# A change to a kernel

A Trainium2 kernel in raw Bass. Each change is traced through the code before it is run; then its result is given, and at the end why.

## The inputs

From the reference program:

~~~python
D_MODEL = 1024
BATCH = 1
SEQ = 512
DEPTH = 2
HEAD_DIM = 64
H_A = D_MODEL // HEAD_DIM
KV_A = 4
G_A = H_A // KV_A
WINDOW_A = 128
BLOCK_A = 128
H_B = D_MODEL // HEAD_DIM
DILATED_GROUPS = ((128, 1), (512, 4), (2048, 16))
N_GROUPS_B = len(DILATED_GROUPS)
BLOCK_B = 64
D_FF = -(-8 * D_MODEL // (3 * 256)) * 256
RMS_EPS = 1e-6
NEG = -1e30
DEPTH_2 = 1
CTX_LEN = 256
GRID_W = 64
H_M = 8
D_HM = 64
W_M = H_M * D_HM
H_R = 8
D_HR = 64
W_R = H_R * D_HR
MIX_W = W_M + W_R
W_LORA = 64
A_LORA = 64
G_LORA = 128
CONV_K = 3
CONV_CH = 2 * W_M + 3 * W_R
SECTION_WIDTHS = (W_M, W_M, W_R, W_R, W_R, W_M, W_M, 4 * H_M, W_LORA, W_LORA, A_LORA, G_LORA)
IN_COLS = sum(SECTION_WIDTHS)
SPLIT_POINTS = tuple(int(v) for v in np.cumsum(SECTION_WIDTHS)[:-1])
CHUNK = 64
N_GROUPS = 4
E_PER_GROUP = 8
N_EXPERTS = N_GROUPS * E_PER_GROUP
TOP_K_IN_GROUP = 2
D_EXPERT = 512
MOE_BLOCK = 256
ALPHA = (2.0 * DEPTH_2) ** 0.25
BETA = (8.0 * DEPTH_2) ** -0.25
DECAY_SCALE = math.exp(-0.5)
def setup_inputs(seed=0):
    out = dict(first_inputs(seed))
    for name, value in second_inputs(seed + 1).items():
        if name != "x":
            out[name + "_2"] = value
    return out
def setup_inputs(seed=0):
    import zlib
    import numpy as np
    out = dict(_drawn_inputs(seed))
    spreads = {}
    factors = {'norm_mix': 3.337,
     'sink_a': 21.344,
     'ctx_2': 3.955,
     'c_ctx_2': 3.542,
     'm_bias_i_2': 14.157,
     'm_bias_f_2': 2.698,
     'm_norm_w_2': 4.641,
     'r_kk_2': 138.409,
     'r_ka_2': 3.158,
     'r_norm_w_2': 4.119,
     'r_norm_b_2': 19.394,
     'ln2_b_2': 2.823,
     'rt_g_b_2': 19.681,
     'rt_e_b_2': 14.563}
    for name, (base, spread) in spreads.items():
        noise = np.random.default_rng([zlib.crc32(name.encode()), seed]).standard_normal(out[name].shape)
        drawn = base * np.exp(spread * noise) if base else spread * noise
        out[name] = jnp.asarray(drawn.astype(out[name].dtype))
    for name, factor in factors.items():
        out[name] = (out[name] * factor).astype(out[name].dtype)
    return out
~~~

## The kernel

This version passes the check below. Parts that the changes do not touch are left out, as marked.

~~~python
from contextlib import ExitStack
import numpy as np
import concourse.bass as bass
from concourse import mybir
F32 = mybir.dt.float32
F32R = mybir.dt.float32r
U32 = mybir.dt.uint32
FLAG = mybir.dt.bfloat16
ALU = mybir.AluOpType
ACT = mybir.ActivationFunctionType
AX = mybir.AxisListType
P = 128
# ... lines 13 to 15 left out
TT = T // P
DH = 64
# ... lines 18 to 22 left out
RING = 4
# ... lines 24 to 32 left out
class Weights:
# ... lines 34 to 36 left out
        self.at, self.split, self.whole_units = 0, 0, 0
# ... lines 38 to 71 left out
    def feed(self, sp, units, ahead=RING, first=0, rounds=0, between=None):
# ... lines 73 to 77 left out
        last = max(0, min(units - RING + ahead, self.units - RING - self.at))
        whole = last // RING
        if between is not None:
# ... lines 81 to 89 left out
        for i in range(max(first, whole * RING), last):
# ... lines 91 to 103 left out
class Core:
    def __init__(self, nc):
        self.nc, self.retired = nc, []
    def semaphores(self, name, names):
        fresh = [self.nc.alloc_semaphore(f"{name}_{n}") for n in names]
# ... lines 109 to 112 left out
class Normed:
    NAMES = ("h_hi_ready", "h_lo_ready", "summed", "mean_ready", "root_ready", "rstd_ready", "turned", "columns_ready")
# ... lines 115 to 119 left out
    def use(self, semaphores):
        n = len(self.NAMES)
        (self.h_hi_ready, self.h_lo_ready, self.summed, self.mean_ready, self.root_ready, self.rstd_ready, self.turned,
# ... lines 123 to 153 left out
    def take_columns(self, dve):
        dve.wait_ge(self.turned, 1)
# ... lines 156 to 166 left out
    def turn(self, pe):
# ... lines 168 to 172 left out
        m.then_inc(self.turned, 1)
# ... lines 174 to 190 left out
def ffn_stage(nc, c, w, h, x, gain, name, next_gain=None, ahead=1, rows=()):
    with ExitStack() as ctx:
# ... lines 193 to 196 left out
        normed, squares_of = Normed(ctx, nc, c, x, h, gain, name), sb("squares", [P, 2, T])
        zsum = sb("zsum", [P, T]) if next_gain is not None else None
# ... lines 199 to 203 left out
        bank = c.bank
        units = U_GATE_UP + U_DOWN
        with nc.Block() as block:
# ... lines 207 to 221 left out
            def _(pe):
                def gate_up(first, j, i):
                    unit = w.parts(pe, j, first + i)
                    if first + i >= 2:
                        pe.wait_ge(whole_ready, j * RING + (first + i - 1))
                    for half in range(2):
                        for k in range(DC):
                            b = (half * DC + k) * P
                            if first + i == 0 and half == 0:
# ... lines 231 to 239 left out
                for m_ in range(DC):
                    if m_ >= 2:
                        pe.wait_ge(added, m_ - 1)
                    for k in range(FC):
# ... lines 244 to 253 left out
                        elif k == FC - 1:
                            m.then_inc(down_done, 1)
                if next_gain is not None:
# ... lines 257 to 282 left out
            def _(dve):
# ... lines 284 to 296 left out
                for m_ in range(DC):
# ... lines 298 to 302 left out
                    if next_gain is not None:
# ... lines 304 to 374 left out
def out_stage(nc, c, w, o, parts, x, name, kept=None, context=None):
    BANKS = 7 if context else 8
    with ExitStack() as ctx:
# ... lines 378 to 380 left out
        bank = c.bank
        if context:
            context.use(more)
        with nc.Block() as block:
            @block.sync
            def _(sp):
                if kept is not None:
                    sp.wait_ge(o_ready, DC)
                    sp.dma_start(x[:, :, :], kept).then_inc(x_back, 16)
                if context:
                    w.feed(sp, U_OUT - 1)
                    context.store(sp)
                    w.feed(sp, U_OUT, first=U_OUT - 1)
# ... lines 394 to 437 left out
            def _(dve):
# ... lines 439 to 443 left out
                if kept is not None:
# ... lines 445 to 464 left out
    bank = c.bank
    with ExitStack() as ctx:
        normed = Normed(ctx, nc, c, x, h, gain, "proj_a", columns=1, fresh=True)
# ... lines 468 to 603 left out
def attention_stage(nc, c, w, items, name, sink, project=None, modulation=None):
    N = len(items)
    WIDE = max(i.keys for i in items)
    DEEP = 2 if WIDE <= T else 1
    LAG = 2
    SB = LAG + 1
    HALVES = range(2)
    with ExitStack() as ctx:
# ... lines 612 to 614 left out
        probT = sb("probT", [P, 2, WIDE])
        top, negtop, den, sunk, total, rden = (sb(n, [P, N, 2]) for n in ("top", "negtop", "den", "sunk", "total", "rden"))
        (scores_done, biased, negtop_ready, sink_shifted, prob_ready, sunk_ready, total_ready, rden_ready, prob_scaled,
         turned, probT_ready, out_done, out_copied, pair_chunk_done, pair_chunk_copied, *more) = c.semaphores(name, (
             "scores_done", "biased", "negtop_ready", "sink_shifted", "prob_ready", "sunk_ready", "total_ready",
             "rden_ready", "prob_scaled", "turned", "probT_ready", "out_done", "out_copied", "pair_chunk_done",
             "pair_chunk_copied") + (Modulation.NAMES if modulation else ()))
        if modulation:
            modulation.use(more)
            w.whole_units += U_ADA
        O = c.bank[6]
        per = project.chunks if project else 0
        pairs = project.pairs if project else 0
# ... lines 628 to 633 stand in the diff
            if half == 1 and i >= N - in_pair:
                return [c.bank[7], O[:, P:3 * P]]
            return [c.wide[2]]
        def PT_parts(i, half):
            at, parts = 0, []
            for place in PT(i, half):
                wide = min(place.shape[-1], items[i].keys - at)
# ... lines 641 to 643 left out
        def chunks_after(i):
            if not project or i >= N:
# ... lines 646 to 652 left out
        with nc.Block() as block:
# ... lines 654 to 657 left out
            if modulation:
# ... lines 659 to 667 left out
            def _(pe):
# ... lines 669 to 682 left out
                def transposes(i, half):
                    n = 2 * i + half
                    pe.wait_ge(prob_scaled, n + 1)
                    before = n - 2 if DEEP == 2 or i >= N - in_pair + 1 or len(PT(i, half)) == 2 else n - 1
                    if before >= 0:
                        pe.wait_ge(probT_ready, before + 1)
                    for place, at, wide in PT_parts(i, half):
                        if at and i >= 1:
                            pe.wait_ge(out_copied, i)
                        for t in range(wide // P):
                            m = pe.transpose(place[:, t * P:(t + 1) * P], prob[:, i % SB, half, at + t * P:at + (t + 1) * P], c.ident[:, :])
                    m.then_inc(turned, 1)
# ... lines 695 to 705 stand in the diff
                    pair_chunk(0, j)
                for i in range(N + LAG + 1):
                    chunks = chunks_after(i)
                    if i < N:
                        it = items[i]
                        if i >= DEEP:
                            pe.wait_ge(biased, 2 * (i - DEEP) + 2)
# ... lines 713 to 720 left out
                    if LAG + 1 <= i:
                        values(i - LAG - 1)
                    if modulation:
                        for n in modulation.units_at(i, N):
                            modulation.tensor(pe, n)
                    for chunk in chunks[-1:]:
                        pair_chunk(*chunk, range(DC // 2))
                    if LAG <= i < N + LAG:
                        transposes(i - LAG, 0)
                    for chunk in chunks[-1:]:
                        pair_chunk(*chunk, range(DC // 2, DC))
                    if LAG <= i < N + LAG:
                        transposes(i - LAG, 1)
                if modulation:
                    modulation.add_strips(pe)
            @block.vector
            def _(dve):
                def scale_of(i):
                    dve.wait_ge(prob_ready, 2 * i + 2)
                    if sink is not None:
# ... lines 741 to 743 left out
                    src = den if sink is None else total
                    dve.reciprocal(rden[:, i, :], src[:, i, :]).then_inc(rden_ready, 1)
                    dve.wait_ge(rden_ready, i + 1)
                    keys = items[i].keys
                    for half in HALVES:
                        dve.tensor_scalar(prob[:, i % SB, half, 0:keys], prob[:, i % SB, half, 0:keys], rden[:, i, half:half + 1], None,
# ... lines 750 to 756 stand in the diff
                    project.copy(dve, w, 0, j, pair_chunk_done, pair_chunk_copied)
                for i in range(N + LAG + 1):
                    if i < N:
                        it = items[i]
                        dve.wait_ge(scores_done, i + 1)
                        if i >= SB:
                            dve.wait_ge(turned, 2 * (i - SB) + 2)
                        for half in HALVES:
                            dve.tensor_tensor_reduce(prob[:, i % SB, half, 0:it.keys], S(i, half)[:, 0:it.keys], it.dist, -it.slopes[half],
                                                     -3e38, ALU.add, ALU.max, top[:, i, half:half + 1]).then_inc(biased, 1)
                        dve.wait_ge(biased, 2 * i + 2)
                        dve.tensor_scalar(negtop[:, i, :], top[:, i, :], -1.0, None, ALU.mult).then_inc(negtop_ready, 1)
                        if sink is not None:
                            at = it.heads[0]
                            dve.tensor_tensor(sunk[:, i, :], sink[:, at:it.heads[1] + 1:it.heads[1] - at], top[:, i, :],
                                              ALU.subtract).then_inc(sink_shifted, 1)
                    out_first = len(PT(i, 1)) == 2
                    if i >= LAG + 1 and out_first:
                        copy_out(i - LAG - 1)
                    if 0 <= i - LAG + 1 < N:
                        scale_of(i - LAG + 1)
                    for chunk in chunks_after(i)[:-1]:
                        project.copy(dve, w, *chunk, pair_chunk_done, pair_chunk_copied)
                    if i >= LAG + 1 and not out_first:
                        copy_out(i - LAG - 1)
                    for chunk in chunks_after(i)[-1:]:
                        project.copy(dve, w, *chunk, pair_chunk_done, pair_chunk_copied)
                    if i == N:
                        w.write_hi_by(dve, project.units if project else U_ADA)
                    if i == N + 1:
# ... lines 787 to 789 left out
                    if modulation:
                        for n in modulation.units_at(i, N):
                            if n % 2 == 1:
                                modulation.turn(dve, n // 2)
                if modulation:
                    modulation.finish(dve)
            @block.scalar
            def _(act):
                def write_due(due):
                    for n in due:
                        if n:
                            w.write_hi(act, 0, n)
                if modulation:
# ... lines 803 to 809 stand in the diff
                        for half in HALVES:
                            act.activation(prob[:, i % SB, half, 0:it.keys], prob[:, i % SB, half, 0:it.keys], ACT.Exp,
                                           bias=negtop[:, i, half:half + 1], accum_out=den[:, i, half:half + 1]).then_inc(prob_ready, 1)
# ... lines 813 to 818 stand in the diff
                    if i >= LAG:
                        if i - LAG >= 1:
                            act.wait_ge(out_done, i - LAG)
                        for half in HALVES:
                            act.wait_ge(turned, 2 * (i - LAG) + half + 1)
                            for place, at, wide in PT_parts(i - LAG, half):
                                copied = act.copy(probT[:, half, at:at + wide], place[:, 0:wide])
# ... lines 826 to 831 stand in the diff
def attention_a_items(q, k_, v, dist, o):
    items = []
    for m in range(DC):
        heads = [m // 4 * 8 + m % 4 + 4 * half for half in range(2)]
        kvs = [m // 4 * 2 + half for half in range(2)]
        rows = [slice(half * DH, (half + 1) * DH) for half in range(2)]
        for b in range(TT):
            first, last = max(0, b - 1), min(TT, b + 2)
            off = (first - b + 1) * P
            keys = (last - first) * P
            items.append(PairItem(heads, [slopes()[h] for h in heads], dist[:, off:off + keys],
                                  [[(half, slice(0, P), q[r, m, b * P:(b + 1) * P], k_[r, m // 4, first * P:last * P], 0) for half, r in enumerate(rows)]],
                                  [[(v[:, t, kv * DH:(kv + 1) * DH], t - first, 0, P) for kv in kvs] for t in range(first, last)],
                                  o[:, m, b * P:(b + 1) * P]))
    return items
# ... lines 847 to 850 left out
def attention_b_items(qk, v, dist, o):
    items = []
    for m in range(DC):
# ... lines 854 to 857 left out
        for r in range(TT):
# ... lines 859 to 866 left out
            items.append(PairItem(heads, [slopes()[h] for h in heads], dist[:, r, :], scores, values,
                                  o[:, m, :].rearrange("p (i r) -> p r i", r=4)[:, r, :]))
    return items
# ... lines 870 to 891 left out
        normed = Normed(ctx, nc, c, x, h, gain, "v_b", columns=2)
# ... lines 893 to 961 left out
MC = DM // P
NH = 8
CTX = 256
TA = CTX + T
TAT = TA // P
# ... lines 967 to 1067 left out
ORDER = ([0, 1, 2, 3, 4, 5], [1, 0, 5, 4, 3, 2])
# ... lines 1069 to 1071 left out
PROJECTED = [("mixed", 0), ("lw", 0), ("conv", 0), ("conv", 1)]
# ... lines 1073 to 1077 left out
    def step(ins, wait=True):
# ... lines 1079 to 1084 left out
GATE_NAMES = ("dve_step", "neg_ready", "exp_ready", "ln_ready", "pre_ready", "post_ready", "turned", "cleared")
class Gates:
# ... lines 1087 to 1093 left out
    def use(self, semaphores):
        (self.dve_step, self.neg_ready, self.exp_ready, self.ln_ready, self.pre_ready, self.post_ready, self.turned, self.cleared) = semaphores
# ... lines 1096 to 1127 left out
    def edges(self, dve):
# ... lines 1129 to 1132 left out
        for d in range(2):
            side = slice(SIDE[d], SIDE[d] + NH)
            last = self.m[side, ends[d]]
            self.step(dve.tensor_copy(small[side, 1, :], self.b[side, ends[d]]), False)
            if d == 0:
                self.step(dve.tensor_copy(small[side, 0, 1:TAT], last[:, 0:TAT - 1]), False)
            else:
                self.step(dve.tensor_copy(small[side, 0, 2:TAT - 1], last[:, 3:TAT]), False)
                self.step(dve.tensor_copy(small[side, 0, 0:1], last[:, 1:2]), False)
                self.step(dve.tensor_copy(small[side, 0, TAT - 1:TAT], last[:, 0:1]))
# ... lines 1143 to 1155 left out
    def exponents(self, act):
        act.wait_ge(self.pre_ready, 1)
        for x in (self.g.inter, self.reset, self.m):
            act.activation(x[0:GR, :], x[0:GR, :], ACT.Exp).then_inc(self.post_ready, 1)
    def tensor(self, pe, c):
        pe.wait_ge(self.post_ready, 3)
        pe.wait_ge(self.pre_ready, 1)
        for n in range(3 * TAT):
            a, t = n // TAT, n % TAT
            pe.matmul(c.bank[4 + n // 9][:, n % 9 * GR:(n % 9 + 1) * GR], self.g.rows[a][0:GR, t * P:(t + 1) * P],
                      c.ident[0:GR, 0:GR], start=True, stop=True).then_inc(self.turned, 1)
def project_in_stage(nc, c, w, h, u, pads, entry, gates, constants):
    items = PROJECTED
# ... lines 1169 to 1174 left out
    ends = [n % 2 == 1 or n + 1 == len(items) for n in range(len(items))]
# ... lines 1176 to 1189 left out
    with nc.Block() as block:
# ... lines 1191 to 1210 left out
        def _(pe):
# ... lines 1212 to 1227 left out
            for n, (kind, m) in enumerate(items):
# ... lines 1229 to 1241 left out
            pe.wait_ge(copied, len(items) - 1)
# ... lines 1243 to 1250 left out
            pe.wait_ge(copied, len(items))
            gates.tensor(pe, c)
        @block.scalar
        def _(act):
# ... lines 1255 to 1262 left out
            for n, (kind, m) in enumerate(items):
# ... lines 1264 to 1280 left out
                elif kind == "lw":
# ... lines 1282 to 1284 left out
                elif kind == "mixed":
# ... lines 1286 to 1288 left out
                    for dst, at in ((u.li, 0), (u.lf, 64)):
                        for side in SIDE:
                            to, of = slice(side, side + NH), slice(at + side, at + side + NH)
                            act.activation(dst[to, CTX:TA], lat(n)[of, :], ACT.Identity, bias=u.bias[of, :])
                            last = act.activation(dst[to, 0:CTX], con(n)[of, :], ACT.Identity, bias=u.bias[of, :])
                    last.then_inc(copied, 1)
                elif kind == "lg":
# ... lines 1296 to 1299 left out
            gates.exponents(act)
# ... lines 1301 to 1304 left out
        def _(dve):
            entry.vector(dve, w)
            following = 2
            for n, (kind, m) in enumerate(items):
# ... lines 1309 to 1386 left out
def mlstm_stage(nc, c, u, g, hsum):
    with ExitStack() as ctx:
# ... lines 1389 to 1409 left out
        with nc.Block() as block:
# ... lines 1411 to 1491 left out
            def _(dve):
# ... lines 1493 to 1518 left out
                for n, (d, p, t) in enumerate(steps):
# ... lines 1520 to 1534 left out
                    if following is not None:
# ... lines 1536 to 1566 left out
def rwkv_prepare_stage(nc, c, u, r, f, rates_of, mask_loads, ident, begun):
    N = 2 * MC
    RB = 2
    with ExitStack() as ctx:
# ... lines 1571 to 1586 left out
        (z_done, sg_ready, kap_ready, a_done, a_ready, grown_ready, rn_ready, heads_ready,
         spread, kh_ready, kmod_ready, rk_ready, minus_ready, bonus_done, bonus_ready, g_done, g_ready, turned, v_copied, rates_loaded, summed,
         edges_ready, exp_ready, m_done, masks_loaded, one_ka_ready, gain_step, edge_ready, gain_ready, lw_ready, blank_ready) = c.semaphores("rp", (
             "z_done", "sg_ready", "kap_ready", "a_done", "a_ready", "grown_ready",
             "rn_ready", "heads_ready", "spread", "kh_ready", "kmod_ready", "rk_ready", "minus_ready", "bonus_done", "bonus_ready", "g_done",
             "g_ready", "turned", "v_copied", "rates_loaded", "summed", "edges_ready", "exp_ready", "m_done",
# ... lines 1593 to 1604 left out
        with nc.Block() as block:
            @block.sync
            def _(sp):
# ... lines 1608 to 1611 left out
                for i, (m, d) in enumerate(order):
                    sp.wait_ge(m_done, i + 1)
                    first = ORDER[d][0]
                    if i == 1:
                        sp.wait_ge(g_done, MC)
                    sp.dma_start(f.first[d][:, m, :, :], out[:, d, first, :, :]).then_inc(f.first_here[d], 16)
                    if first > 0:
                        sp.dma_start(f.scratch[d, 0:first, :, m].rearrange("t p a x -> p t a x"), out[:, d, 0:first, :, :]).then_inc(f.stored[d], 16)
                    sp.dma_start(f.scratch[d, first + 1:TAT, :, m].rearrange("t p a x -> p t a x"), out[:, d, first + 1:TAT, :, :]).then_inc(f.stored[d], 16)
                sp.wait_ge(masks_loaded, 16 * len(mask_loads))
            @block.gpsimd
            def _(pool):
# ... lines 1624 to 1633 left out
                for d in range(2):
                    pool.wait_ge(edges_ready, N - 1 + d)
# ... lines 1636 to 1644 left out
                pool.wait_ge(turned, TAT)
# ... lines 1646 to 1649 left out
            def _(pe):
# ... lines 1651 to 1693 left out
                def turn(t):
# ... lines 1695 to 1700 left out
                    mm.then_inc(turned, 1)
# ... lines 1702 to 1736 left out
            def _(act):
# ... lines 1738 to 1744 left out
                def exponents(i):
                    m, d = order[i]
                    act.wait_ge(summed, i + 1)
                    if i >= RB:
                        act.wait_ge(m_done, i - RB + 1)
                    act.activation(halves(down[:, i % RB, :, own[d]]), sums(i)[:, :, :, 0:P], ACT.Exp, scale=-DECAY)
                    act.activation(halves(down[:, i % RB, :, P * d:P * d + 1]), sums(i)[:, :, :, P:P + 1], ACT.Exp, scale=DECAY)
                    act.copy(edges[:, d, :, m, :].rearrange("p e (h j) -> p e h j", h=2),
                             sums(i)[:, :, :, P:P + 2].rearrange("p h j e -> p e h j")).then_inc(edges_ready, 1)
                    act.activation(halves(tiles(up[:, i % RB, :])), sums(i)[:, :, :, 0:P], ACT.Exp, scale=DECAY).then_inc(exp_ready, 1)
# ... lines 1755 to 1757 left out
                def values(t):
                    act.wait_ge(turned, t + 1)
# ... lines 1760 to 1780 left out
                for i in range(N):
                    exponents(i)
# ... lines 1783 to 1841 left out
def rwkv_stage(nc, c, r, f, masks, hsum, mixed, mo, room):
    with ExitStack() as ctx:
        def sb(n, shape, dt=F32):
            return ctx.enter_context(nc.sbuf_tensor(f"rw_{n}", shape, dt))
        both = range(2)
# ... lines 1847 to 1851 left out
        def F(p, d):
            if p == 0:
                return f.first[d]
            return F0[:, p % 2, :, :, :] if d == 0 else (f.first[1], *F1)[p % 3]
# ... lines 1856 to 1859 left out
        S, S2 = [sb(f"S{d}", [P, MC, DH]) for d in both], [sb(f"S2{d}", [P, MC, DH]) for d in both]
        sq, st = base[0][:, :, :].rearrange("p h e -> p (h e)"), sb("st", [P, TT, 4, NH])
        names = ("loaded0", "loaded1", "au_done", "filled", "x_started", "pair_done", "pair_masked", "xt_started", "q_done", "q_ready",
                 "xx_done", "x_ready", "tm_done", "tm_copied", "base_done", "base_ready", "u_first_done", "u_first_moved",
                 "base_rest_done", "base_rest_ready", "u_done", "u_ready", "y_done", "y_added", "gain_done", "s2_ready", "s_ready", "baseT_done", "baseT_ready")
        fresh = c.semaphores("rw", [f"{n}{d}" for n in names for d in both] + ["norm_step", "var_ready", "root_ready", "normed", "turned", "mixed",
                                                                               "x_taken", "root_inverted"])
        loaded = fresh[0:2], fresh[2:4]
        (au_done, filled, x_started, pair_done, pair_masked, xt_started, q_done, q_ready, xx_done, x_ready,
         tm_done, tm_copied, base_done, base_ready, u_first_done, u_first_moved, base_rest_done, base_rest_ready, u_done, u_ready, y_done, y_added, gain_done, s2_ready,
         s_ready, baseT_done, baseT_ready) = [fresh[n:n + 2] for n in range(4, 2 * len(names), 2)]
        norm_step, var_ready, root_ready, normed, turned, mixed_ready, x_taken, root_inverted = fresh[2 * len(names):]
# ... lines 1872 to 1874 left out
        half = [slice(0, DH), slice(DH, P)]
# ... lines 1876 to 1890 left out
        with nc.Block() as block:
# ... lines 1892 to 1912 left out
            def _(pe):
                def starts(p, d):
# ... lines 1915 to 1918 left out
                    if p >= 2:
                        pe.wait_ge(s_ready[d], p)
                    elif p == 1:
# ... lines 1922 to 1987 left out
                def chain(p, d, part):
                    t = tile(p, d)
                    pairs_of_heads = [(m, [(a, half[a], slice((2 * m + a) * DH, (2 * m + a + 1) * DH)) for a in both]) for m in range(MC)]
                    if part == 0:
                        if p < TAT - 1:
                            pe.wait_ge(tm_copied[d], 2 * p + 1)
                        else:
                            pe.wait_ge(pair_masked[d], TAT * NH)
                        pe.wait_ge(s_ready[d], p + 1)
                        for m, heads in pairs_of_heads:
                            for a, rows, hs in heads:
                                pe.matmul(side[d][0][rows, m * P:(m + 1) * P], S[d][rows, m, :], F(p, d)[rows, m, 0, :], start=m == 0, stop=False)
                        for m, heads in pairs_of_heads:
                            for a, rows, hs in heads:
                                mm = pe.matmul(side[d][0][rows, m * P:(m + 1) * P], r.vtm[:, t, hs], G[1 - p % 2][:, d, 2 * m + a, 2 * P:3 * P], start=False, stop=m == MC - 1)
                        mm.then_inc(baseT_done[d], 1)
                    elif part == 1:
                        pe.wait_ge(baseT_ready[d], p + 1)
                        for m in range(MC):
                            for part in (source(d), 1 - source(d)):
                                mm = pe.matmul(side[d][1][half[part], m * P:(m + 1) * P], baseT[d][:, m, half[part]], c.ident[:, :],
                                               start=m == 0, stop=m == MC - 1 and part == source(d))
                        mm.then_inc(base_done[d], 1)
                    else:
                        pe.wait_ge(u_ready[d], 2 * p + 2)
                        if t >= 2:
                            for m, heads in pairs_of_heads:
                                for a, rows, hs in heads:
                                    pe.matmul(side[d][0][rows, m * P:(m + 1) * P], S[d][rows, m, :], F(p, d)[rows, m, 1, :], start=m == 0, stop=False)
                            for m, heads in pairs_of_heads:
                                for a, rows, hs in heads:
                                    pe.matmul(side[d][0][rows, m * P:(m + 1) * P], r.vtm[:, t, hs], G[1 - p % 2][:, d, 2 * m + a, 3 * P:4 * P], start=False, stop=False)
                                for a, rows, hs in heads:
                                    mm = pe.matmul(side[d][0][rows, m * P:(m + 1) * P], U[d][:, 2 * m + a, :], G[1 - p % 2][:, d, 2 * m + a, P:2 * P],
                                                   start=False, stop=m == MC - 1)
                            mm.then_inc(y_done[d], 1)
                        if p < TAT - 1:
                            for m, heads in pairs_of_heads:
                                ms = slice(m * DH, (m + 1) * DH)
                                for a, rows, hs in heads:
                                    pe.matmul(side[d][1][rows, ms], tm[d][:, 0, hs], U[d][:, 2 * m + a, :], start=True, stop=False)
                                for a, rows, hs in heads:
                                    mm = pe.matmul(side[d][1][rows, ms], tm[d][:, 1, hs], r.vtm[:, t, hs], start=False, stop=True)
                            mm.then_inc(gain_done[d], 1)
# ... lines 2032 to 2071 left out
                def last_output_ended(d):
                    p = TAT - 1
                    pe.wait_ge(u_ready[d], 2 * p + 2)
                    for m in range(MC):
                        for a in both:
# ... lines 2077 to 2087 stand in the diff
                for d in both:
                    starts(0, d)
                for m in range(MC):
                    for d in both:
                        pairs(0, d, m)
                for p in range(TAT):
                    for k in range(1, LAST + 1):
                        for s in range(SLOTS):
# ... lines 2096 to 2099 left out
                            elif k >= 2:
                                xx_step(p, k - 1, 1, 1)
                            elif p >= 1:
                                xx_step(p - 1, LAST, 1, 1)
                            at = SLOTS * (k - 1) + s
                            if p >= 1:
# ... lines 2106 to 2108 left out
                                elif at == 1:
                                    chain(p - 1, 0, 0)
                                elif at == 2:
                                    chain(p - 1, 1, 0)
                                    chain(p - 1, 0, 1)
                                elif at == 3:
                                    chain(p - 1, 1, 1)
                                elif at == 4:
                                    first_outputs(p - 1)
                                elif at == 5:
                                    rest_of_base(p - 1)
                                elif at == 6:
                                    rest_of_outputs(p - 1)
# ... lines 2122 to 2135 stand in the diff
                                elif at >= 12:
                                    pairs(p + 1, at % 2, (at - 12) // 2)
                xx_step(TAT - 1, LAST, 1, 1)
                first_outputs(TAT - 1)
# ... lines 2140 to 2146 left out
            def _(dve):
                for d in both:
                    dve.memset(S[d][:, :, :], 0.0).then_inc(s_ready[d], 1)
# ... lines 2150 to 2185 left out
                def finish(p, d):
# ... lines 2187 to 2197 left out
                    if p < TAT - 1:
                        dve.tensor_tensor(S2[d][:, :, :], S[d][:, :, :], by_four(side[d][1], 0), ALU.add).then_inc(s2_ready[d], 1)
                        dve.wait_ge(s2_ready[d], p + 1)
                        dve.tensor_tensor(S[d][:, :, :], S2[d][:, :, :], f.gain[:, d, :, t:t + 1].broadcast_to([P, MC, DH]),
                                          ALU.mult).then_inc(s_ready[d], 1)
# ... lines 2203 to 2205 left out
                def center_hidden(t, part):
# ... lines 2207 to 2210 left out
                    elif part == 1:
                        dve.wait_ge(norm_step, 5 * t + 2)
                        step(dve.tensor_tensor(x, x, st[:, t, 0, :].unsqueeze(2).broadcast_to([P, NH, DH]), ALU.subtract), False)
                    elif part == 2:
# ... lines 2215 to 2221 left out
                def scale_hidden(t):
                    x = by_head(hsum[:, t, :])
                    dve.wait_ge(root_ready, t + 1)
                    dve.reciprocal(st[:, t, 3, :], st[:, t, 2, :]).then_inc(root_inverted, 1)
# ... lines 2226 to 2232 stand in the diff
                    start_x(0, d)
                for m in range(MC):
                    for d in both:
                        mask_pairs(0, d, m)
                for p in range(TAT):
                    for k in range(1, LAST + 1):
                        for s in range(SLOTS):
                            if s >= 1:
                                grow(p, k, (s - 1) % 2, (s - 1) // 2)
                            elif k >= 2:
                                grow(p, k - 1, 1, 1)
                            elif p >= 1:
# ... lines 2245 to 2271 left out
            def _(act):
# ... lines 2273 to 2284 left out
                def carry(p, d, part):
                    a, z = source(d), 1 - source(d)
                    if part == 0:
                        act.wait_ge(baseT_done[d], p + 1)
                        act.copy(baseT[d], side[d][0].rearrange("p (m t) -> p m t", t=P)).then_inc(baseT_ready[d], 1)
                    elif part == 1:
                        act.wait_ge(base_done[d], p + 1)
                        act.copy(base[d][half[a], :, :], by_head(side[d][1][half[a]])).then_inc(base_ready[d], 1)
                    elif part == 2:
                        act.wait_ge(u_first_done[d], p + 1)
                        act.copy(U[d][half[z], :, :], by_head(side[d][0][half[a]])).then_inc(u_first_moved[d], 1)
                    elif part == 3:
                        act.copy(U[d][half[a], :, :], by_head(side[d][0][half[a]])).then_inc(u_ready[d], 1)
                    elif part == 4:
                        act.wait_ge(base_rest_done[d], p + 1)
                        act.copy(base[d][half[z], :, :], by_head(side[d][1][half[z]])).then_inc(base_rest_ready[d], 1)
                    else:
                        act.wait_ge(u_done[d], p + 1)
                        act.copy(U[d][half[z], :, :], by_head(side[d][0][half[z]])).then_inc(u_ready[d], 1)
                for p in range(TAT):
                    for k in range(1, LAST + 1):
                        for s in range(SLOTS):
# ... lines 2307 to 2316 stand in the diff
                                    carry_turned(p - 1, 1)
                                elif at == 1:
                                    carry(p - 1, 0, 0)
                                elif at == 2:
                                    carry(p - 1, 1, 0)
                                    carry(p - 1, 0, 1)
                                elif at == 3:
                                    carry(p - 1, 1, 1)
                                elif at in (4, 5, 6):
                                    for d in both:
                                        carry(p - 1, d, (2, 4, 5)[at - 4])
                                    if at == 4:
                                        for d in both:
                                            carry(p - 1, d, 3)
                                elif at == 13 and p <= TT:
                                    act.wait_ge(var_ready, p)
                                    act.activation(st[:, p - 1, 2, :], st[:, p - 1, 1, :], ACT.Sqrt).then_inc(root_ready, 1)
                for part in range(2, 6):
                    carry(TAT - 1, 0, part)
class HeadNorm:
# ... lines 2337 to 2344 left out
    def use(self, semaphores):
        n = len(self.NAMES)
        (self.heads_ready, self.summed, self.centered, self.squared, self.square_summed, self.var_ready, self.root_ready, self.rstd_ready,
         self.gain_ready, self.spread, self.shift_ready, self.scaled, self.gained, self.mixed_ready, self.x_back) = semaphores[:n]
# ... lines 2349 to 2366 left out
    def vector(self, dve):
# ... lines 2368 to 2382 left out
        for m in range(MC):
# ... lines 2384 to 2390 left out
            dve.tensor_tensor(self.y[m], self.y[m], self.bonus[:, m, :], ALU.add).then_inc(self.mixed_ready, 1)
# ... lines 2392 to 2425 left out
def route_stage(nc, c, w, o, x, kept, g, bonus, rows, hT, consts, loads, route, tokens, tail_loads, tail_loaded, tail_rows, pair_rows, out, places):
    NR = E_GROUPS + EXPERTS
    rt, rt_bias, iota, earlier, pairs = consts
    with ExitStack() as ctx:
# ... lines 2430 to 2432 left out
        normed, h = route.normed, route.tokens
# ... lines 2434 to 2458 left out
        before, total = counts[:, 0:TT * EXPERTS], counts[:, TT * EXPERTS:]
        logits, SLOTS_AT = c.bank[2][:, 0:TT * NR], c.bank[1][:, 0:2 * P]
        TURN = c.wide[0], c.wide[2]
        with nc.Block() as block:
# ... lines 2463 to 2483 left out
            def _(pe):
                def tile(t, halves, first_k, last_k):
                    for k in range(first_k, last_k):
                        if k >= MC:
                            pe.wait_ge(head.mixed_ready, k - MC + 1)
# ... lines 2489 to 2538 left out
                for t in range(2):
                    for n in range(2):
                        tile(t, (0, 1), MC + 2 * n, MC + 2 * n + 1)
                        turn_x(2 + t, n)
                        last = tile(t, (0, 1), MC + 2 * n + 1, MC + 2 * n + 2)
                    last.then_inc(tile_done, 1)
# ... lines 2545 to 2702 left out
class Tail:
    def __init__(self, sb, route, both, rows, rows_loaded, pair_rows, out, squares, semaphores):
        self.route, self.x, self.both, self.rows, self.rows_loaded, self.pair_rows, self.out = route, route.normed, both, rows, rows_loaded, pair_rows, out
# ... lines 2706 to 2740 left out
    def vector(self, dve):
        gate, scale, shift = self.rows
        def combine(t):
            low, high = slice(0, T), slice(T, D)
            first, second, x = self.both[t][:, 0, :], self.both[t][:, 1, :], self.x[:, t, :]
# ... lines 2746 to 2750 left out
            dve.scalar_tensor_tensor(out=first[:, low], in0=second[:, low], scalar=self.route.share[:, t, 1:2], in1=first[:, low],
                                     op0=ALU.mult, op1=ALU.add).then_inc(self.combined, 1)
            dve.wait_ge(self.combined, 3 * t + 1)
            dve.tensor_tensor_reduce(x[:, high], x[:, high], first[:, high], 1.0, 0.0, ALU.add, ALU.add, self.sums[:, t, 1:2]).then_inc(self.summed, 1)
            dve.wait_ge(self.combined, 3 * t + 2)
            dve.tensor_tensor(first[:, low], first[:, low], gate[:, low], ALU.mult).then_inc(self.combined, 1)
            dve.wait_ge(self.combined, 3 * t + 3)
            dve.tensor_tensor_reduce(x[:, low], x[:, low], first[:, low], 1.0, 0.0, ALU.add, ALU.add, self.sums[:, t, 0:1]).then_inc(self.summed, 1)
# ... lines 2759 to 2778 left out
def experts_of(nc, c, w, route, tokens, pair_rows, tail_rows, rows_loaded, out, sb, places, tokens_stored, logits_done, blank_ready, semaphores):
    ALL = U_EXPERT * EXPERTS
    base = w.at + U_OUT2
    def at(n, place, shape, dt=F32):
        return nc.alloc_sbuf_tensor_at(f"ex_{n}", shape, dt, offset=places[place])
    w_hi, w_lo = [[at(f"{n}{i}", f"{n}{i}", [P, UNIT], F32R) for i in range(RING)] for n in ("w_hi", "w_lo")]
    both = [at(f"both{t}", place, [P, 2, D])[:, :, :] for t, place in enumerate(("w_hi2", "w_hi3", "w_lo2", "w_lo3"))]
# ... lines 2786 to 2870 left out
    def tensor(pe):
# ... lines 2872 to 2876 left out
        def products(dst, a_hi, a_lo, b_hi, b_lo, first, last):
            pe.matmul(dst, a_hi, b_hi, start=first, stop=False)
            pe.matmul(dst, a_hi, b_lo, start=False, stop=False)
            return pe.matmul(dst, a_lo, b_hi, start=False, stop=last)
# ... lines 2881 to 2915 left out
    def scalar(act):
# ... lines 2917 to 2921 left out
        def step(e, j2, s):
# ... lines 2923 to 2933 left out
            elif s == EXPERTS - 1:
# ... lines 2935 to 2954 left out
    def vector(dve):
# ... lines 2956 to 2961 left out
        def step(e, j2, s):
# ... lines 2963 to 2974 left out
            elif s == EXPERTS - 1:
# ... lines 2976 to 3009 left out
def second_block(nc, c, w, a, x, mod, mod1, mod_rows, ctx_parts, out, upto, dump):
    with ExitStack() as block_ctx:
# ... lines 3012 to 3017 left out
        route.normed = nc.alloc_sbuf_tensor_at("y2", [P, TT, D], F32, offset=kept_at)
# ... lines 3019 to 3021 left out
        def at(part, which=0, plus=False):
            return lambda k: (mod1 if plus else mod)[:, part * DC + k, which:which + 1]
        with ExitStack() as mixer_ctx:
# ... lines 3025 to 3032 left out
            def view(first, count, wide):
                return late[:, first:first + count * wide].rearrange("p (k t) -> p k t", t=wide)
# ... lines 3035 to 3038 left out
            f.stored, f.first_here = [[nc.alloc_semaphore(f"factors_{n}{d}") for d in range(2)] for n in ("stored", "first")]
            f.first = [late[:, 2048:4096].rearrange("p (m a t) -> p m a t", m=MC, a=4)]
            f.scratch = nc.dram_tensor("factors", [2, TAT, P, MC, 4, P], F32, kind="Internal").ap()
            with ExitStack() as in_ctx:
# ... lines 3043 to 3048 left out
                f.first.append(nc.alloc_sbuf_tensor_at("first_factors", [P, MC, 4, P], F32, offset=gates_at))
                u.bias = si("gate_bias", [P, 16])[:, 0:1]
                with ExitStack() as m_ctx:
                    def smm(n, shape, dt=F32):
                        return m_ctx.enter_context(nc.sbuf_tensor(n, shape, dt))
# ... lines 3054 to 3127 left out
    at = 0
# ... lines 3129 to 3136 left out
def first_block(nc, c, w, a, x, mod, mod1, mod_rows, ctx_parts, upto, dump):
    with ExitStack() as first:
# ... lines 3139 to 3142 left out
        with ExitStack() as layer:
# ... lines 3144 to 3151 left out
            with ExitStack() as m_ctx:
                modulation = Modulation(m_ctx, nc, c, w, cond[:, :, :], ada_b[:, :], mod, mod1)
# ... lines 3154 to 3194 left out
        c.bank = [c.wide[i // 2][:, i % 2 * 512:(i % 2 + 1) * 512] for i in range(8)]
# ... lines 3196 to 3247 left out
        for half in range(2):
# ... lines 3249 to 3258 left out
    at = np.cumsum([0, DM, DM, DM, DM, DM, DM, DM, 4 * NH, 64, 64, 64, P])
# ... lines 3260 to 3299 left out
    before = [i[:, None] < i[None, :], i[:, None] > i[None, :]]
# ... lines 3301 to 3368 left out
~~~

## The check

Each version is built for the chip and then run in the instruction-level simulator with its race detector on. The run must end, and the outputs must be finite and agree with the reference within bounds. A version can fail by a data race, a semaphore race, a deadlock, NaN or inf, wrong values, a read of memory that it has not written, or a refusal by the build. The simulator fills memory that was never written with NaN and refuses most reads of bytes that still belong to an earlier tile. The race detector takes semaphore waits and drains, with what follows from them, as order. Queue order serves between TensorE's matmuls and transposes, except in the row-tile case below; on another engine it does not order a compute instruction's write after an earlier compute instruction's read, whatever the distance. It also counts as data races, when nothing orders them, two engines on one PSUM bank and 32-partition quadrant, reads included; two matmuls from different row tiles of one tiling mode into one bank and quadrant; and two Pool instructions in which different Q7 cores both read or both write the same 16 partitions, the cores being counted from each operand's start partition. A wait on an engine's compute instruction covers its earlier compute instructions. Most reads of SBUF or PSUM bytes last written under another tensor's name are refused, padding included.

## Change 1, to the kernel above

~~~diff
--- before.py
+++ after.py
@@ -628,6 +628,9 @@
         in_pair = N // pairs if pairs else N + 1
         def S(i, half):
             return c.bank[2 * half + i % 2] if DEEP == 2 else c.wide[half]
+        OUTS = 2 if DEEP == 2 else 1
+        def out_of(i):
+            return O[:, i % OUTS * P:(i % OUTS + 1) * P]
         def PT(i, half):
             if DEEP == 2:
                 return [c.bank[4 + half]]
@@ -695,11 +698,11 @@
                 def values(i):
                     it = items[i]
                     pe.wait_ge(probT_ready, 2 * i + 2)
-                    if i >= 1:
-                        pe.wait_ge(out_copied, i)
+                    if i >= OUTS:
+                        pe.wait_ge(out_copied, i - OUTS + 1)
                     for n, parts in enumerate(it.values):
                         for half, (value, t, first, last) in enumerate(parts):
-                            m = pe.matmul(O[half * DH:(half + 1) * DH, first:last], value, probT[:, half, t * P + first:t * P + last],
+                            m = pe.matmul(out_of(i)[half * DH:(half + 1) * DH, first:last], value, probT[:, half, t * P + first:t * P + last],
                                           start=(n == 0), stop=(n == len(it.values) - 1))
                     m.then_inc(out_done, 1)
                 for j in range(per):
@@ -750,7 +753,7 @@
                                           ALU.mult).then_inc(prob_scaled, 1)
                 def copy_out(i):
                     dve.wait_ge(out_done, i + 1)
-                    dve.tensor_copy(items[i].out, O[:, 0:P]).then_inc(out_copied, 1)
+                    dve.tensor_copy(items[i].out, out_of(i)).then_inc(out_copied, 1)
                 if modulation:
                     modulation.prepare(dve)
                 for j in range(per):
@@ -803,7 +806,7 @@
                     modulation.scalar(act)
                 for j in range(0, per, 2):
                     w.write_hi(act, 0, j // 2 + 1)
-                for i in range(N + LAG):
+                def exponents(i):
                     if i < N:
                         it = items[i]
                         act.wait_ge(negtop_ready, i + 1)
@@ -813,6 +816,9 @@
                         if sink is not None:
                             act.wait_ge(sink_shifted, i + 1)
                             act.activation(sunk[:, i, :], sunk[:, i, :], ACT.Exp).then_inc(sunk_ready, 1)
+                for i in range(N + LAG):
+                    if not modulation:
+                        exponents(i)
                     due = [unit_of(*chunk) for chunk in chunks_after(i)]
                     if len(due) == 2 or i < LAG:
                         write_due(due)
@@ -826,6 +832,8 @@
                             copied.then_inc(probT_ready, 1)
                             if half == 0 and len(due) == 1:
                                 write_due(due)
+                    if modulation:
+                        exponents(i)
     w.end(project.units if project else U_ADA, 1)
 def slopes():
     return [2.0 ** (-8.0 * (h + 1) / HEADS) for h in range(HEADS)]
@@ -2077,11 +2085,11 @@
                             mm = pe.matmul(LAST_Y[d][half[a], m * P:(m + 1) * P], U[d][:, 2 * m + a, :], G[1 - p % 2][:, d, 2 * m + a, P:2 * P],
                                            start=False, stop=m == MC - 1)
                     mm.then_inc(y_done[d], 1)
-                def turn_hidden():
-                    pe.wait_ge(normed, TT)
-                    for d in both:
-                        pe.wait_ge(s_ready[d], TAT)
-                    for m in range(MC):
+                def turn_hidden(d):
+                    if d == 0:
+                        pe.wait_ge(normed, TT)
+                    pe.wait_ge(s_ready[d], TAT)
+                    for m in range(2 * d, 2 * d + 2):
                         for t in range(TT):
                             mm = pe.transpose(side[m // 2][m % 2][:, t * P:(t + 1) * P], hsum[:, t, m * P:(m + 1) * P], c.ident[:, :])
                         mm.then_inc(turned, 1)
@@ -2122,14 +2130,13 @@
                                 elif at in (7, 8):
                                     chain(p - 1, at - 7, 2)
                             if p == TAT - 1:
-                                if at == 11:
-                                    turn_hidden()
-                                elif at == 14:
-                                    pe.wait_ge(mixed_ready, MC)
-                                if at in (14, 15):
-                                    chain(p, at - 14, 0)
-                                elif at in (16, 17):
-                                    chain(p, at - 16, 1)
+                                if at in (11, 12):
+                                    turn_hidden(at - 11)
+                                elif at in (15, 16):
+                                    pe.wait_ge(mixed_ready, 2 * (at - 14))
+                                    chain(p, at - 15, 0)
+                                elif at in (17, 18):
+                                    chain(p, at - 17, 1)
                             if p + 1 < TAT:
                                 if at in (10, 11):
                                     starts(p + 1, at - 10)
@@ -2226,7 +2233,7 @@
                     dve.wait_ge(root_inverted, t + 1)
                     dve.tensor_tensor(x, x, st[:, t, 3, :].unsqueeze(2).broadcast_to([P, NH, DH]), ALU.mult).then_inc(normed, 1)
                 def mix_hidden(m):
-                    dve.wait_ge(turned, MC)
+                    dve.wait_ge(turned, m + 1)
                     dve.scalar_tensor_tensor(out=mixed[:, m, :], in0=side[m // 2][m % 2], scalar=c.cols[:, COLS["m_norm_w"] + m:COLS["m_norm_w"] + m + 1],
                                              in1=mo[:, m, :], op0=ALU.mult, op1=ALU.mult).then_inc(mixed_ready, 1)
                 for d in both:
@@ -2307,10 +2314,10 @@
                             carry_q(p, k, s % 2, s // 2)
                             at = SLOTS * (k - 1) + s
                             if p == TAT - 1:
-                                if at in (14, 15):
-                                    carry(p, at - 14, 0)
-                                elif at in (16, 17):
-                                    carry(p, at - 16, 1)
+                                if at in (15, 16):
+                                    carry(p, at - 15, 0)
+                                elif at in (17, 18):
+                                    carry(p, at - 17, 1)
                             if p >= 1:
                                 if at == 0:
                                     carry_turned(p - 1, 0)
~~~

### Trace

1. The hunks in order.
   - `attention_stage`: adds `OUTS` (2 when `DEEP == 2`, else 1) and `out_of(i)`, columns `i % OUTS * P` onward of `O = c.bank[6]`.
   - PE `values`: the wait becomes `out_copied >= i - OUTS + 1`, taken only from `i >= OUTS`; the output becomes `out_of(i)`.
   - DVE `copy_out`: reads `out_of(i)`.
   - ACT: the Exp block becomes `exponents(i)`, called at the top of an iteration without modulation and at its end with it.
   - `rwkv_stage` PE: `turn_hidden(d)` handles two m values per call, at slots 11 and 12; the last chains move to 15–18, with waits on `mixed_ready` of 2 and 4.
   - DVE `mix_hidden(m)`: waits `turned >= m + 1`.
   - ACT: `carry` parts 0 and 1 of the last step move to 15–18.

2. `out_of`, columns and legality. For `OUTS = 2` the slots are columns 0:128 and 128:256 of fp32, bytes 0–511 and 512–1023 of bank 6's 2 KiB. The matmul takes `out_of(i)[half * DH:(half + 1) * DH, first:last]`, so half 0 writes partitions 0–63 and half 1 writes 64–127. Both operands stay legal, and a slot is written by `values(i)` before `copy_out(i)` reads it behind `out_done >= i + 1`. With `OUTS = 1` everything reduces to the former code, so the extra `O[:, P:3 * P]` piece of `PT`, used only when `DEEP` is 1, does not meet the new slot.

3. Is `DEEP == 2` used at all? `attention_a_items` builds keys as `(last - first) * P` with at most three blocks: 384. T is 512, so `WIDE <= T` holds, `DEEP = 2`, `OUTS = 2`. N is DC*TT = 8*4 = 32 items there.

4. Is the slot itself protected against reuse? `values(2)` waits `out_copied >= 1`, so `copy_out(0)` has finished with columns 0:128. `values(31)` waits `out_copied >= 30`, which covers item 29, the previous user of its slot. By address the double buffer is sound.

5. Is the bank protected? Both slots lie in bank 6 and cover all four quadrants. The Trainium skill's PSUM page says that a TensorE write and a VectorE read on one bank and 32-partition quadrant collide even on disjoint columns, and that the hardware does not arbitrate. So `values(i)` has to be ordered after `copy_out(i - 1)`, not merely after `copy_out(i - 2)`. Formerly `pe.wait_ge(out_copied, i)` gave exactly that.

6. Does another wait supply that order? First trip, i = 1.
   - `values(1)` is in PE iteration 4, since it is called as `values(i - LAG - 1)`. `OUTS` is 2, so it no longer waits on `out_copied` at all.
   - It waits `probT_ready >= 4`: ACT's copies of item 1, in ACT iteration 3.
   - Those wait `turned` up to 4 and `out_done >= 1`, that is `values(0)` finished. ACT iteration 3 without modulation begins with `exponents(3)`, behind `negtop_ready >= 4`.
   - DVE iteration 3 issues the negtop of item 3, then `scale_of(2)`, then `copy_out(0)`, since `len(PT(i, 1))` is 1 and `out_first` is false. The negtop precedes the copy, so waiting for it covers nothing of the copy.
   - PE iteration 4 waits `biased >= 2 * (4 - 2) + 2 = 6`: item 2, DVE iteration 2, again before the copy.
   - `transposes(1, ...)` waits `prob_scaled >= 4`, scaled in DVE iteration 2.
   Thus `copy_out(0)` and `values(1)` both follow `values(0)`, with no printed wait between the two.

7. Could `pair_chunk` close it? Its body and lines 713 to 720 are left out. With a project, a chunk wait on `pair_chunk_copied` might happen to cover an earlier `copy_out`, because DVE's last chunk copy of an iteration follows the copy-out. The tail settles this without those lines: `chunks_after` has `if not project or i >= N` as its way out, and the PE's score block is under `if i < N`.

8. Tail, N = 32.
   - `copy_out(30)` is in DVE iteration 33; `values(31)` is in PE iteration 34.
   - `values(31)` waits `probT_ready >= 64` and `out_copied >= 30`.
   - `probT_ready` 64 comes from ACT iteration 33, waiting `out_done >= 31` and `turned >= 64`.
   - `transposes(31, ...)` waits `prob_scaled >= 64`, from `scale_of(31)` in DVE iteration 32, and `probT_ready` up to 62.
   - `copy_out(30)` waits `out_done >= 31` and increments `out_copied` to 31, which `values(31)` does not require.
   No printed chain passes from that increment to `values(31)`. PE iteration 34 has no scores, no chunks and no transposes. The write of bank 6 columns 128:256 and the read of columns 0:128 on the same partitions are therefore unordered.

9. Does the moved `exponents` with modulation deadlock? In ACT iteration i the copies of item i-2 come first. Their transposes are in PE iteration i and need `prob_scaled` from DVE iteration i-1, which needs `exponents(i - 2)` from ACT iteration i-2. `values(i - 3)`, for `out_done`, needs copies from ACT iteration i-1. Every dependence points back, so no cycle forms. The `if i < N` guard remains for the two extra trips.

10. `rwkv_stage`. `turn_hidden(0)` writes `side[0]` behind `normed >= TT` and `s_ready[0] >= TAT`; `turn_hidden(1)` writes `side[1]` behind `s_ready[1]`. `turned` reaches m+1 after m, matching `mix_hidden(m)`. Each side entry is four 128-column fp32 blocks, a full bank, so reading m while m+1 is written touches another bank. The chain on side 0 waits `mixed_ready >= 2` (m = 0, 1) and on side 1 waits 4. ACT's carries move to matching slots, and `pairs` already runs through slot 19 (m up to 3), so 18 exists. The place of the `mix_hidden` calls is left out; nothing printed faults this part.

11. Weighing. Counts and values agree, so nothing printed suggests a hang or a wrong result ahead of the conflict. The two-slot output shares one PSUM bank between a PE write and a DVE read that the shortened wait leaves unordered, and the tail shows it independently of hidden lines. The forecast is a data race by PSUM bank conflict in `attention_stage`.

Verdict before the run: it fails with a data race (chance of passing: 4 in 100).

### Result

The version failed with a data race.

~~~text
PsumBankConflict: PSUM bank conflict (core 0): PE WRITE(wide3) and the earlier DVE READ(wide3) both use PSUM bank 6, partitions 0-31, and nothing orders them: the earlier instruction is DVE instruction #76 and engine PE is only synchronized with DVE instructions through #65.
Prior Instruction I-1508 : DVE TensorCopy wait:S[att_a_out_done]>=1 out=[dt.float32@o_a_set:[[4096, 128], [1, 128]]] in=[dt.float32@wide3_set:[[1024, 128], [1, 128]]]  update:S[att_a_out_copied]++1
Current Instruction I-764 :  PE Matmult wait:S[att_a_probT_ready]>=4 out=[dt.float32@wide3_set+128:[[1024, 64], [1, 128]]] in=[dt.float32@att_a_probT_set:[[768, 128], [1, 128]], dt.float32@v_a_set:[[1024, 128], [1, 64]]] start_tensor_calc=True stop_tensor_calc=False tile_size=(128, 64) tile_position=(0, 0) 
~~~

## Trying a fix

Steps 5 and 6 found it: PE's `values(1)` (I-764, `probT_ready` >= 4, columns from 128) against DVE #76, `copy_out(0)` (`out_done` >= 1), on bank 6. PE knows DVE only through #65, so the shortened wait must cover the previous copy again, for every item.

~~~diff
--- before.py
+++ after.py
@@ -699,6 +699,6 @@
                     it = items[i]
                     pe.wait_ge(probT_ready, 2 * i + 2)
-                    if i >= OUTS:
-                        pe.wait_ge(out_copied, i - OUTS + 1)
+                    if i >= 1:
+                        pe.wait_ge(out_copied, i)
                     for n, parts in enumerate(it.values):
                         for half, (value, t, first, last) in enumerate(parts):
~~~

`values(i)` now follows `copy_out(i - 1)`, and `copy_out(i)` follows `values(i)` through `out_done`, so bank 6 has one user at a time, the tail included. The copy is in DVE iteration i + 2 and the wait in PE iteration i + 3, so no cycle forms. The slots, moved exponents and split `turn_hidden` stay. The remaining risk is a second fault in `rwkv_stage`, whose `mix_hidden` calls are left out, or in the unprinted modulation code. Chance of passing: 85 in 100.

The patched version failed with a data race.

~~~text
RaceCondition: Single-core race (core 0)
WRITE(late) without proper synchronization with prior op READ(late) which is PE instruction #13137, but this WRITE is only synchronized with PE instructions through #13136.
Prior Instruction I-19320 :  PE Matmult wait:S[rw_s_ready1]>=6 out=[dt.float32@wide3_set:[[1024, 128], [1, 128]]] in=[dt.float32@ident_set:[[128, 128], [1, 128]], dt.float32@late_set+256:[[11264, 128], [1, 128]]] start_tensor_calc=True stop_tensor_calc=True is_transpose=True tile_size=(128, 128) tile_position=(0, 0) 
[cut]
~~~

### A second try, on top of the first

The PSUM conflict is gone; a second fault that it hid now shows. The prior read, PE #13137, waits `rw_s_ready1` >= 6 and transposes `late` columns 256 to 383. That is the first transpose of `turn_hidden(1)`, m = 2, t = 0, from `hsum`. The writer is cut off; it knows PE only through #13136. It is likely `mix_hidden(0)`, if `mixed` overlays `hsum` in `late`: `mixed[:, 0, :]` would fill 512 columns, all heads of token tile 0, which all four m values read. The change lowered its wait from `turned >= MC` to `turned >= m + 1`, so m = 0 no longer waits for the transposes of m = 2 and 3. The repair has to hold every overwrite until all have read; the same slip affects later m, so the shared wait is the place.

~~~diff
--- before.py
+++ after.py
@@ -2234,5 +2234,5 @@
                     dve.tensor_tensor(x, x, st[:, t, 3, :].unsqueeze(2).broadcast_to([P, NH, DH]), ALU.mult).then_inc(normed, 1)
                 def mix_hidden(m):
-                    dve.wait_ge(turned, m + 1)
+                    dve.wait_ge(turned, MC)
                     dve.scalar_tensor_tensor(out=mixed[:, m, :], in0=side[m // 2][m % 2], scalar=c.cols[:, COLS["m_norm_w"] + m:COLS["m_norm_w"] + m + 1],
                                              in1=mo[:, m, :], op0=ALU.mult, op1=ALU.mult).then_inc(mixed_ready, 1)
~~~

With `turned >= MC`, every `mix_hidden` follows both `turn_hidden` calls, while their split and the later chains stay. The writer was already synchronized through the PE instruction just before `turn_hidden(1)`, whose own needs, `normed` and `s_ready`, come earlier, so a deadlock is unlikely. The chains still wait for 2 and 4 of `mixed_ready`. The main doubt is the writer's identity, since the message is cut, and the hidden places of the calls. Chance of passing: 88 in 100.

The patched version passed the check.

The run confirms that both restored waits together pass; the patched version was not run on a chip. They cure both faults. `out_of` keeps its two column slots, but a matmul of one item no longer overlaps the copy of the one before, so the slots gain no overlap; early mixing is given up too. That the cut-off writer is a `mix_hidden` call, and that `mixed` overlays `hsum`, are guesses at lines that are not shown, which the pass fits. "later m" holds for 1; `mix_hidden(3)` always waited 4.

## Why change 1 failed

The deciding rule, in the message and on the Trainium skill's PSUM page, is that a TensorE write and a VectorE read on one bank and quadrant conflict even at disjoint columns. Before the change, `if i >= 1: pe.wait_ge(out_copied, i)` kept them apart.

The second fault has the rule of a write after a read: a wait that proves an operation's own input ready does not free a destination that other instructions still read as their source. `dve.wait_ge(turned, MC)` protected this before the change. The message as printed does not name the writer, and which left-out line places `mixed` on those bytes is not shown, so that reading is likely, not proven.

A chip would be harmed by the first fault if the two accesses overlap: the skill page measured `PSUM_COLLISION` with wrong reader data. That overlap on this kernel is not run.

The trace in hindsight. The forecast was right about the first failure. Step 5 decided it, with step 6 following the very pair that the message names. The result settles step 7's doubt about the left-out `pair_chunk` lines for this pair: no wait there orders it. Step 8's later pair, items 30 and 31, is not run in the failing version, the failure coming first.

Step 10 did not reach the second race. It matched `turned` to the bank that `mix_hidden(m)` reads, but did not ask whether its destination `mixed` shares bytes with `hsum`, which the later transposes still read. The lines that would show it are left out.

To carry over. When a PSUM output is double-buffered by columns inside one bank and the wait for the reader is loosened, check that the new write is still ordered after the other slot's read: bank and quadrant decide, not columns. When a wait for a whole group is cut to a count per item, check also who still reads the bytes that the item overwrites.
